# A change to a kernel

A Trainium2 kernel in raw Bass. Each change is traced through the code before it is run; then its result is given, and at the end why.

## The inputs

From the reference program:

~~~python
D_MODEL = 1024
BATCH = 1
SEQ = 512
DEPTH = 1
CHUNK = 64
MIX_WIDTH = D_MODEL
GM_WIDTH = MIX_WIDTH // 2
GM_BLOCK = 128
GM_GROUPS = 4
GM_CH = GM_WIDTH // GM_GROUPS
MLA_HEADS = 8
QK_NOPE = 64
QK_ROPE = 32
QK_DIM = QK_NOPE + QK_ROPE
V_DIM = 64
MLA_WIDTH = MLA_HEADS * V_DIM
Q_LORA = 384
KV_LORA = 256
ROPE_THETA = 10000.0
Q_BLOCK = 128
IN_COLS = 2 * GM_WIDTH + Q_LORA + KV_LORA + QK_ROPE
N_EXPERTS = 64
TOP_K = 8
N_GROUPS = 8
TOPK_GROUPS = 4
EXPERT_FF = 256
SHARED_FF = 256
ROUTED_SCALE = 2.5
EXPERT_BLOCK = 8
EPS = 1e-6
kernel_name = "hybrid_gmlp_mla_moe_adaln_trunk"
_drawn_inputs = setup_inputs
def setup_inputs(seed: int = 0) -> dict:
    key = jax.random.key(seed)
    ks = jax.random.split(key, 32)
    L, D = DEPTH, D_MODEL
    def nrm(k, shape, scale):
        return jax.random.normal(k, shape, dtype=jnp.float32) * scale
    def gain(k, shape):
        return 1.0 + 0.02 * jax.random.normal(k, shape, dtype=jnp.float32)
    offset = jax.random.randint(ks[2], (BATCH, 1), 0, 256, dtype=jnp.int32) * CHUNK
    positions = offset + jnp.arange(SEQ, dtype=jnp.int32)[None, :]
    return {
        "x": nrm(ks[0], (BATCH, SEQ, D), 1.0),
        "c": nrm(ks[1], (BATCH, D), 1.0),
        "positions": positions,
        "norm_mix_g": gain(ks[3], (L, D)),
        "norm_ffn_g": gain(ks[4], (L, D)),
        "w_ada": nrm(ks[5], (L, D, 6 * D), 0.5 * D ** -0.5),
        "b_ada": nrm(ks[6], (L, 6 * D), 0.02),
        "w_in": nrm(ks[7], (L, D, IN_COLS), D ** -0.5),
        "gm_ln_g": gain(ks[8], (L, GM_GROUPS, GM_CH)),
        "gm_ln_b": nrm(ks[9], (L, GM_GROUPS, GM_CH), 0.02),
        "gm_ws": nrm(ks[10], (L, GM_GROUPS, GM_BLOCK, GM_BLOCK), GM_BLOCK ** -0.5),
        "gm_bs": gain(ks[11], (L, GM_GROUPS, GM_BLOCK)),
        "q_a_g": gain(ks[12], (L, Q_LORA)),
        "w_q_up": nrm(ks[13], (L, Q_LORA, MLA_HEADS * QK_DIM), Q_LORA ** -0.5),
        "kv_a_g": gain(ks[14], (L, KV_LORA)),
        "w_kv_up": nrm(ks[15], (L, KV_LORA, MLA_HEADS * (QK_NOPE + V_DIM)), KV_LORA ** -0.5),
        "q_norm_g": gain(ks[16], (L, QK_DIM)),
        "k_norm_g": gain(ks[17], (L, QK_DIM)),
        "out_norm_g": gain(ks[18], (L, MIX_WIDTH)),
        "w_out": nrm(ks[19], (L, MIX_WIDTH, D), MIX_WIDTH ** -0.5),
        "w_router": nrm(ks[20], (L, D, N_EXPERTS), D ** -0.5),
        "router_bias": nrm(ks[21], (L, N_EXPERTS), 0.01),
        "w_exp_gate": nrm(ks[22], (L, N_EXPERTS, D, EXPERT_FF), D ** -0.5),
        "w_exp_up": nrm(ks[23], (L, N_EXPERTS, D, EXPERT_FF), D ** -0.5),
        "w_exp_down": nrm(ks[24], (L, N_EXPERTS, EXPERT_FF, D), EXPERT_FF ** -0.5),
        "w_sh_gate": nrm(ks[25], (L, D, SHARED_FF), D ** -0.5),
        "w_sh_up": nrm(ks[26], (L, D, SHARED_FF), D ** -0.5),
        "w_sh_down": nrm(ks[27], (L, SHARED_FF, D), SHARED_FF ** -0.5),
    }
def setup_inputs(seed=0):
    import zlib
    import numpy as np
    out = dict(_drawn_inputs(seed))
    spreads = {}
    factors = {'norm_mix_g': 4.232,
     'gm_ln_g': 27.906,
     'gm_ln_b': 32.392,
     'gm_bs': 23.117,
     'q_a_g': 8.0,
     'kv_a_g': 4.703,
     'q_norm_g': 5.923,
     'k_norm_g': 8.0,
     'out_norm_g': 3.948,
     'norm_ffn_g': 2.926}
    for name, (base, spread) in spreads.items():
        noise = np.random.default_rng([zlib.crc32(name.encode()), seed]).standard_normal(out[name].shape)
        drawn = base * np.exp(spread * noise) if base else spread * noise
        out[name] = __import__('jax').numpy.asarray(drawn.astype(out[name].dtype))
    for name, factor in factors.items():
        out[name] = (out[name] * factor).astype(out[name].dtype)
    return out
~~~

## The kernel

This version passes the check below. Parts that the changes do not touch are left out, as marked.

~~~python
from contextlib import ExitStack
import numpy as np
import concourse.bass as bass
from concourse import mybir
F32 = mybir.dt.float32
F32R = mybir.dt.float32r
I32 = mybir.dt.int32
ALU = mybir.AluOpType
ACT = mybir.ActivationFunctionType
AX = mybir.AxisListType
P = 128
KB = 1024
# ... lines 13 to 25 left out
def trunk_kernel(nc, a, out):
    S, D = a["x"].shape[1:]
    T = S // P
    C = D // P
    GW = a["gm_ln_g"].shape[1] * a["gm_ln_g"].shape[2]
    GG, GB = a["gm_ws"].shape[1:3]
    QL, KL = a["q_a_g"].shape[1], a["kv_a_g"].shape[1]
    QC, KC = QL // P, KL // P
    QD = a["q_norm_g"].shape[1]
    H = a["w_q_up"].shape[2] // QD
# ... lines 36 to 42 left out
    NE, _, FF = a["w_exp_gate"].shape[1:]
    FC = FF // P
    EG = NE // N_GROUPS
    BANK = 512
# ... lines 47 to 51 left out
    scale = float(QD) ** -0.5
    inv_freq = (1.0 / (np.float32(ROPE_THETA) ** (np.arange(0, ROPE, 2, dtype=np.float32) / np.float32(ROPE)))).astype(np.float32)
    h2_dram = nc.dram_tensor("h2_rows", [S, D + NE], F32).ap()
    out_rows = out.rearrange("b s d -> (b s) d")
    with ExitStack() as ctx:
        SLAB = 207 * KB
        ctx.enter_context(nc.sbuf_tensor("slab", [P, SLAB // 4], F32))
        base = nc.sbuf_base - SLAB
        def at(name, kb, shape, dt=F32):
# ... lines 61 to 67 stand in the diff
        w_u = at("w_u_sb", 40, [P, C, GW])
        w_v = at("w_v_sb", 56, [P, C, GW])
        w_lat = at("w_lat_sb", 72, [P, C, LAT])
        ada_w = [at(f"ada_w{i}", kb, [P, C, BANK]) for i, kb in enumerate((94, 110, 40))]
        h = at("h_sb", 126, [P, T, D])
        hT = at("hT", 143, [P, C, S])
        first_w = [at(f"first_w{i}", kb, [P, HK, D]) for i, kb in enumerate((94, 110, 167, 40))]
        acc_sh1 = at("acc_sh1", 159, [P, D])
        acc_g1 = at("acc_g1", 28, [P, D])
# ... lines 77 to 107 left out
        h2 = at("h2_sb", 143, [P, T, D])
# ... lines 109 to 114 left out
        ws_d = at("ws_d", 175.5, [P, FC, D])
# ... lines 116 to 131 left out
        lcol = at("lcol", 33.5, [P, 2])
        lmat = at("lmat", 33.75, [P, 2, MAXX])
# ... lines 134 to 145 stand in the diff
        posm = at("posm", 101, [P, T, NE])
        onehot = at("onehot", 134, [P, T, P])
        sgate = [at(f"sgate{i}", 136 + i, [P, FF]) for i in range(2)]
        hw = [at(f"hw{i}", 138 + i, [P, FF]) for i in range(2)]
        hwT = at("hwT", 140, [P, FC, P])
        hwT_high = at("hwT_high", 183, [P, FC, P], F32R)
        hwT_low = at("hwT_low", 184, [P, FC, P], F32R)
        xe = [at(f"xe{i}", kb, [P, D + NE]) for i, kb in enumerate((141.75, 146, 167, 171.25))]
        keys = at("keys", 155, [P, 2, 2, NE])
        left = at("left", 156, [P, 2 * P])
        found = at("found", 157, [P, P])
        found_T = at("found_T", 157.5, [P, P])
# ... lines 158 to 161 left out
        xeT_high = [at("xeT_high0", 151, [P, C, P], F32R)]
        xeT_low = [at("xeT_low0", 155, [P, C, P], F32R)]
# ... lines 164 to 177 left out
        epsc = small("epsc", [P, 1])
# ... lines 179 to 182 left out
        ss = small("ss", [P, T])
        lnst = small("lnst", [P, T * GG, 6])
        lnmv = small("lnmv", [P, T * GG, 2])
        latss = small("latss", [P, T, 2])
        qkss = small("qkss", [P, 2, T, H])
        oss = small("oss", [P, T, 2])
# ... lines 189 to 220 left out
        g1_col = small("g1_col", [P, C])
        ld = {n: sem("ld_" + n) for n in ("x", "c", "pos", "gmix", "gffn", "small", "ws", "wlat", "wv", "wu", "wq", "wr", "wsh", "wsd")}
# ... lines 223 to 248 stand in the diff
        (d_high_ok, d_low_ok, xe_high_ok, xe_low_ok, hwT_high_ok, hwT_low_ok, gu_mm0, st_y, bias_zero, wup_high_ok, wup_ok, latT_low_ok, wout_high_ok, wout_ok, mixT_high_ok, mixT_low_ok) = (sem(n) for n in (
            "d_high_ok", "d_low_ok", "xe_high_ok", "xe_low_ok", "hwT_high_ok", "hwT_low_ok", "gu_mm0", "st_y", "bias_zero", "wup_high_ok", "wup_ok", "latT_low_ok", "wout_high_ok", "wout_ok", "mixT_high_ok", "mixT_low_ok"))
        (oh_ok, idx_mm, idx_ok, xeT_tr, gu_mm, silu_ok, hw_ok, hwT_tr, d_mm,
# ... lines 252 to 263 stand in the diff
        def after(E, d):
            return E[0], E[1] + d
        def exists(E):
# ... lines 267 to 272 stand in the diff
        apart_sem = {"sp": sem("sp_apart"), "pool": sem("pool_apart")}
        def apart(eng, name):
# ... lines 275 to 300 left out
        lat_cuts = [(n0, min(n0 + BANK, LAT)) for n0 in range(0, LAT, BANK)]
        NL = len(lat_cuts)
# ... lines 303 to 309 stand in the diff
        @block.sync
        def _(sp):
            sp.dma_start(cT[:], a["c"].rearrange("b (p c) -> p (b c)", c=C)).then_inc(ld["c"], 16)
            w_in_v = a["w_in"][0].rearrange("(p c) n -> p c n", c=C)
            for n in range(ADA_FIRST):
                s, k0 = divmod(n, 2)
                src = w_ada_v[:, k0 * HK:(k0 + 1) * HK, s * D:(s + 1) * D]
# ... lines 317 to 321 left out
                if n == 0:
                    sp.dma_start(x[:], x_dram).then_inc(ld["x"], 16)
            sp.dma_start(w_lat[:], w_in_v[:, :, 2 * GW:]).then_inc(ld["wlat"], 16)
            sp.wait_ge(bias_zero, 1)
            for j in range(ADA_FIRST, ADA):
                i, _ = ada_buffer(j)
# ... lines 328 to 332 left out
                if j == ADA_FIRST + 4:
                    sp.wait_ge(hT_tr, 2 * T)
                    sp.dma_start(w_q[:], a["w_q_up"][0].rearrange("(p c) n -> p c n", c=QC)).then_inc(ld["wq"], 16)
                    sp.dma_start(w_kv[:], a["w_kv_up"][0].rearrange("(p c) n -> p c n", c=KC)).then_inc(ld["wq"], 16)
            sp.wait_ge(ada_dve, ADA)
            sp.dma_start(w_u[:], w_in_v[:, :, 0:GW]).then_inc(ld["wu"], 16)
            w_out_v = a["w_out"][0].rearrange("(p c) n -> p c n", c=C)
            sp.wait_ge(up_mm, 4 * T)
# ... lines 341 to 343 left out
            sp.dma_start(w_r[:], a["w_router"][0].rearrange("(p c) n -> p c n", c=C)).then_inc(ld["wr"], 16)
            sp.wait_ge(qk_ok, 2)
            sp.dma_start(gffn[:], bcast(a["norm_ffn_g"], D)).then_inc(ld["gffn"], 16)
            for t in range(T - 1):
                sp.wait_ge(h2_ok, t + 1)
                sp.dma_start(h2_dram[t * P:(t + 1) * P, 0:D], h2[:, t]).then_inc(st_h2, 16)
# ... lines 350 to 358 stand in the diff
                    sp.dma_start(w_gu[half][i][:, m], src).then_inc(ld_gu[half][i], 16)
            def load_down(e, i):
                src = a["w_exp_down"][0, bass.ds(e, 1)].rearrange("o (p c) n -> p (o c) n", c=FC)
# ... lines 362 to 376 stand in the diff
            def extra(i):
                e = sp.value_load(list_i[0:1, bass.ds(i, 1)], min_val=0, max_val=NE - 1)
                sp.wait_ge(d_mm, i + NE)
                apart(sp, "sp")
                load_gate_up(e, 0, 0)
                load_gate_up(e, 0, 1)
                load_down(e, 0)
# ... lines 384 to 386 left out
            sp.wait_ge(st_x, 16 * T)
        @block.gpsimd
        def _(pool):
            pool.memset(ones[:], 1.0).then_inc(consts, 1)
            pool.memset(epsc[:], EPS).then_inc(consts, 1)
# ... lines 392 to 469 left out
        def _(pe):
            def three_passes(dst, xh, xl, wh, wl, start, stop):
                pe.matmul(dst, xh, wh, start=start, stop=False)
                pe.matmul(dst, xh, wl, start=False, stop=False)
                return pe.matmul(dst, xl, wh, start=False, stop=stop)
# ... lines 475 to 612 left out
            for t in range(T):
                tokens = slice(t * P, (t + 1) * P)
                for m in range(2):
                    i = 2 * t + m
                    cols = slice(m * BANK, (m + 1) * BANK)
# ... lines 618 to 653 left out
            def shared_down(t):
# ... lines 655 to 659 left out
                for m in range(2):
                    for j in range(FC):
                        last = pe.matmul(bank[shared_banks(t)[m]][:], hwT[:, j, :], ws_d[:, j, m * BANK:(m + 1) * BANK], start=(j == 0), stop=(j == FC - 1))
                last.then_inc(sd_mm, 1)
            def indices(e, n):
                pe.wait_ge(oh_ok, n + 1)
                for t in range(T):
                    last = pe.matmul(bank[6][:, 0:2], onehot[:, t, :], pay[:, t, bass.ds(e, 1), :].rearrange("p o c -> p (o c)"), start=(t == 0), stop=(t == T - 1))
# ... lines 668 to 686 stand in the diff
                wait(pe, hwT_low_ok, n)
# ... lines 688 to 706 stand in the diff
            shared_gu(1)
# ... lines 708 to 711 left out
            pe.wait_ge(sco_ok, 1)
# ... lines 713 to 717 left out
            last.then_inc(pos_mm, 1)
            shared_hT(0)
            pe.wait_ge(ld["wsd"], 16)
# ... lines 721 to 740 left out
            pe.wait_ge(lmat_ok, 1)
            pe.matmul(bank[6][:, 0:2 * MAXX], ones[0:MAXX, :], lmat[0:MAXX], start=True, stop=True).then_inc(list_mm, 1)
            pe.wait_ge(sh_ok, T)
            def step(E):
                hidden_T(E[1] % 2, num(E))
                if exists(after(E, 1)) and not first(E):
# ... lines 747 to 762 stand in the diff
            act.dma_start(posi[:], a["positions"].rearrange("b (t p) -> p (b t)", p=P), allow_slow_non_contiguous=True).then_inc(ld["pos"], 16)
            act.dma_start(gmix_col[:], a["norm_mix_g"].rearrange("l (p c) -> p (l c)", c=C)).then_inc(ld["gmix"], 16)
            for s in range(2):
                act.dma_start(b_col[s][:], a["b_ada"][:, s * D:(s + 1) * D].rearrange("l (p c) -> p (l c)", c=C)).then_inc(ld["gmix"], 16)
            act.wait_ge(ld["c"], 16)
            act.activation(cact[:], cT[:], ACT.Silu).then_inc(silu_c, 1)
            def copy_mod(j):
                act.wait_ge(ada_mm, j - ADA_FIRST + 1)
                act.copy(mod[:, j // 2, j % 2 * BANK:(j % 2 + 1) * BANK], bank[j % 2][:]).then_inc(mod_ok, 1)
            act.wait_ge(ld["x"], 16)
            for t in range(T):
                last = act.activation(h[:, t], x[:, t], ACT.Square, accum_out=ss[:, t:t + 1])
            last.then_inc(ss_ok, 1)
# ... lines 776 to 782 stand in the diff
                for half in range(2):
                    act.wait_ge(hT_tr, 2 * t + half + 1)
                    act.copy(hT[:, half * 4:half * 4 + 4, t * P:(t + 1) * P], bank[4 + (2 * t + half) % 4][:].rearrange("p (c n) -> p c n", c=4)).then_inc(hT_raw, 1)
# ... lines 786 to 793 left out
            act.wait_ge(ang_ok, 1)
            act.activation(sin[:], ang[:], ACT.Sin).then_inc(trig_ok, 1)
            act.activation(cos[:], turns[:], ACT.Sin).then_inc(trig_ok, 1)
            def load_smalls():
# ... lines 798 to 810 left out
                for dst, src in smalls:
                    act.dma_start(dst, src, allow_slow_non_contiguous=True).then_inc(ld["small"], 16)
            for t in range(T):
                for m, (n0, n1) in enumerate(lat_cuts):
                    i = t * NL + m
                    act.wait_ge(proj_mm, i + 1)
                    act.copy(lat[:, t, n0:n1], bank[2 + i % 4][:, 0:n1 - n0]).then_inc(proj_ok, 1)
                    if t and m == 0:
                        copy_mod(ADA_FIRST + t - 1)
                if t == 0:
# ... lines 821 to 829 stand in the diff
            last.then_inc(latn_ok, 1)
            act.wait_ge(ld["wq"], 32)
            act.wait_ge(proj_mm, V0)
            for high, _, whole in ups:
                act.copy(high, whole).then_inc(wup_high_ok, 1)
            def gelu(dst, i, t):
                act.wait_ge(proj_mm, i + 1)
                act.activation(dst[:, t, :], bank[2 + i % 4][:, 0:GW], ACT.Gelu).then_inc(proj_ok, 1)
# ... lines 838 to 840 left out
            for c in range(QC + KC):
                act.wait_ge(latT_tr, c + 1)
                gain = qa_g[:, c:c + 1] if c < QC else kva_g[:, c - QC:c - QC + 1]
                if c == 0:
                    act.wait_ge(ld["small"], 16 * NSMALL)
# ... lines 846 to 852 stand in the diff
                for m in range(4):
                    i = 4 * t + m
                    act.wait_ge(up_mm, i + 1)
                    if m < 2:
                        act.copy(q[:, t, m * HH:(m + 1) * HH, :], bank[i % 8][:, 0:HH * QD].rearrange("p (h d) -> p h d", h=HH)).then_inc(up_ok, 1)
                    else:
                        src = bank[i % 8][:].rearrange("p (h d) -> p h d", h=HH)
                        act.copy(k[:, t, (m - 2) * HH:(m - 1) * HH, 0:NOPE], src[:, :, 0:NOPE])
                        act.copy(vv[:, t, (m - 2) * HH:(m - 1) * HH, :], src[:, :, NOPE:KVD]).then_inc(up_ok, 1)
                for s, z in enumerate((q, k)):
                    if t:
                        act.wait_ge(ssq_ok, 2 * (t - 1) + s + 1)
# ... lines 865 to 871 stand in the diff
            for i in range(4 * T):
                s, r = divmod(i, 2 * T)
                t, half = divmod(r, 2)
                act.wait_ge(qkT_tr, i + 1)
                if s and r == 0:
                    act.wait_ge(gate_ok, GG)
                act.copy((qT, kT)[s][0:QD, half * 4:half * 4 + 4, t * P:(t + 1) * P], bank[2 + i % 4][0:QD, :].rearrange("p (h n) -> p h n", h=4)).then_inc(qkT_ok, 1)
            def exponential(i):
                t, hd = divmod(i, H)
                act.wait_ge(nmax_ok, i + 1)
                if i >= NPB:
                    act.wait_ge(pT_tr, i - NPB + 1)
                act.activation(prob[i % NPB][:, 0:(t + 1) * P], bank[i % NSB][:, 0:(t + 1) * P], ACT.Exp, bias=nmax[:, t, hd:hd + 1],
                               accum_out=den[:, t, hd:hd + 1]).then_inc(exp_ok, 1)
            def prob_copy(i):
                t, hd = divmod(i, H)
                act.wait_ge(pT_tr, i + 1)
                if i >= NPB:
                    act.wait_ge(av_mm, i - NPB + 1)
                act.copy(probT[i % NPB][:, 0:(t + 1) * P], bank[NSB + i % NTB][:, 0:(t + 1) * P]).then_inc(pT_ok, 1)
            exponential(0)
            for i in range(NI):
                if i + 1 < NI:
# ... lines 895 to 902 stand in the diff
            for c in range(C):
                act.wait_ge(mixT_tr, c + 1)
# ... lines 905 to 911 stand in the diff
                if t == 1:
                    std2(T - 1)
                for half in range(2):
                    i = 2 * t + half
                    act.wait_ge(h2T_tr, i + 1)
                    act.copy(h2T[:, half * 4:half * 4 + 4, t * P:(t + 1) * P], bank[4 + i % 2][:].rearrange("p (c n) -> p c n", c=4)).then_inc(h2T_ok, 1)
            act.wait_ge(rt_mm, 1)
            act.wait_ge(st_h2, 16 * T)
            act.activation(sco[:], bank[6][:, 0:T * NE].rearrange("p (t e) -> p t e", t=T), ACT.Sigmoid).then_inc(sco_ok, 1)
            def shared_silu(t):
                act.wait_ge(sgu_mm, t + 1)
                if t >= 2:
                    act.wait_ge(shw_ok, t - 1)
                act.activation(sgate[t % 2][:], bank[4 + t % 2][:, 0:FF], ACT.Silu).then_inc(ssilu_ok, 1)
            def shared_hT_copy(t):
                act.wait_ge(shT_tr, t + 1)
                if t:
                    act.wait_ge(sd_mm, t)
                act.copy(hwT[:], bank[7][:, 0:FC * P].rearrange("p (j n) -> p j n", j=FC)).then_inc(shT_ok, 1)
# ... lines 931 to 951 stand in the diff
                act.activation(sgate[i][:], bank[2 + i][:, 0:FF], ACT.Silu).then_inc(silu_ok, 1)
            def hidden_high(n):
                act.wait_ge(hwT_tr, n + 1)
# ... lines 955 to 963 stand in the diff
                row_weights(E)
                rows_high(E[1] % 2, num(E))
            act.wait_ge(h2_ok, T)
# ... lines 967 to 986 left out
            def step(E):
                E1, E2 = after(E, 1), after(E, 2)
# ... lines 989 to 1010 left out
        def _(dve):
# ... lines 1012 to 1016 left out
            def first_block(n):
# ... lines 1018 to 1031 left out
                if k0:
                    ins.then_inc(col_ok, 1)
                    dve.wait_ge(col_ok, s + 1)
                dve.engine_nop().then_inc(ada_dve, 1)
            dve.wait_ge(silu_c, 1)
            first_block(0)
            dve.wait_ge(ld["pos"], 16)
            dve.wait_ge(consts, 5)
# ... lines 1040 to 1043 left out
            for piece in TWO_PI:
                link(dve.scalar_tensor_tensor(ang[:], turns[:], -piece, ang[:], ALU.mult, ALU.add))
# ... lines 1046 to 1053 stand in the diff
            dve.wait_ge(col_mm, 1)
            dve.tensor_tensor(sh1_col[:], bank[0][:, 0:C], b_col[0][:], ALU.add)
            dve.wait_ge(col_mm, 2)
            link(dve.tensor_tensor(g1_col[:], bank[1][:, 0:C], b_col[1][:], ALU.add))
            dve.scalar_tensor_tensor(g1_col[:], g1_col[:], 1.0, gmix_col[:], ALU.add, ALU.mult).then_inc(g1_ok, 1)
            dve.wait_ge(g1_ok, 1)
# ... lines 1060 to 1062 left out
            def ada_block(j):
# ... lines 1064 to 1066 left out
                if n >= 3:
                    dve.wait_ge(ada_mm, n - 2)
# ... lines 1069 to 1074 left out
                ins.then_inc(acc_ok, 1)
                dve.wait_ge(acc_ok, n + 1)
                dve.engine_nop().then_inc(ada_dve, 1)
            def lat_sums(t):
# ... lines 1079 to 1083 left out
                else:
                    last.then_inc(stats_ok, 1)
            ada_block(ADA_FIRST)
            for t in range(T):
                ada_block(ADA_FIRST + 1 + t)
                lat_sums(t)
# ... lines 1090 to 1097 stand in the diff
                dve.wait_ge(wup_high_ok, i + 1)
                dve.tensor_tensor(low, whole, high.bitcast(F32), ALU.subtract).then_inc(wup_ok, 1)
            for c in range(QC + KC):
                dve.wait_ge(latT_ok, c + 1)
# ... lines 1102 to 1106 left out
                    last = dve.bn_stats(lnst[:, t * GG + g, :], v[:, t, g * P:(g + 1) * P])
            link(last)
# ... lines 1109 to 1115 stand in the diff
                for g in range(GG):
                    s = t * GG + g
                    last = dve.tensor_scalar(v[:, t, g * P:(g + 1) * P], v[:, t, g * P:(g + 1) * P], lnmv[:, s, 0:1], lnmv[:, s, 1:2], ALU.subtract, ALU.mult)
            link(last)
            link(dve.tensor_tensor(v[:], v[:], ln_g[:].unsqueeze(1).to_broadcast([P, T, GW]), ALU.mult))
            dve.tensor_tensor(v[:], v[:], ln_b[:].unsqueeze(1).to_broadcast([P, T, GW]), ALU.add).then_inc(v_ok, 1)
            link(dve.tensor_scalar(qn_g[:], qn_g[:], scale, None, ALU.mult))
            for i in range(2 * T):
# ... lines 1124 to 1130 stand in the diff
            for s, (z, gain) in enumerate(((q, qn_g), (k, kn_g))):
                for t in range(T):
                    last = dve.tensor_tensor(z[:, t], z[:, t], qkss[:, s, t, :].unsqueeze(2).to_broadcast([P, H, QD]), ALU.mult)
                link(last)
                for t in range(T):
                    last = dve.tensor_tensor(z[:, t], z[:, t], gain[:].unsqueeze(1).to_broadcast([P, H, QD]), ALU.mult)
                link(last)
                z1, z2 = z[:, :, :, NOPE:NOPE + RH], z[:, :, :, NOPE + RH:QD]
# ... lines 1139 to 1157 left out
            def outputs(t):
                dve.wait_ge(av_mm, (t + 1) * H)
                link(dve.reciprocal(den[:, t, :], den[:, t, :]))
                dve.tensor_tensor(mixed[:, t, GW:D].rearrange("p (h d) -> p h d", h=H), bank[6 + t % 2][:].rearrange("p (h d) -> p h d", h=H),
                                  den[:, t, :].unsqueeze(2).to_broadcast([P, H, VD]), ALU.mult).then_inc(o_ok, 1)
                dve.wait_ge(o_ok, t + 1)
                for s in range(2):
                    last = dve.tensor_tensor_reduce(osq[:, s * GW:(s + 1) * GW], mixed[:, t, s * GW:(s + 1) * GW], mixed[:, t, s * GW:(s + 1) * GW], 1.0, 0.0, ALU.mult, ALU.add, oss[:, t, s:s + 1])
                if t < T - 1:
                    link(last)
                else:
                    last.then_inc(oss_ok, 1)
            dve.wait_ge(gate_ok, GG)
            for i in range(NI):
                row_max(i)
# ... lines 1173 to 1181 stand in the diff
            for c in range(C):
                dve.wait_ge(mixT_high_ok, c + 1)
                dve.scalar_tensor_tensor(mixT_low[:, c, :], bank[c % 6][:], on_g[:, c:c + 1], mixT_high[:, c, :].bitcast(F32), ALU.mult, ALU.subtract).then_inc(mixT_low_ok, 1)
            dve.wait_ge(ld["gffn"], 16)
            dve.wait_ge(mod_ok, ADA - ADA_FIRST)
            dve.scalar_tensor_tensor(mod[:, G2], mod[:, G2], 1.0, gffn[:], ALU.add, ALU.mult).then_inc(g2_ok, 1)
            dve.wait_ge(g2_ok, 1)
            def residual(t):
                for m in range(2):
                    i = 2 * t + m
                    cols = slice(m * BANK, (m + 1) * BANK)
                    dve.wait_ge(out_mm, i + 1)
                    dve.tensor_tensor(xtmp[:, cols], bank[i % 4][:], mod[:, GATE1, cols], ALU.mult).then_inc(x1_ok, 1)
                    dve.wait_ge(x1_ok, i + 1)
# ... lines 1196 to 1202 stand in the diff
            for t in range(T):
                residual(t)
                norm2(t)
            dve.wait_ge(sco_ok, 1)
            dve.wait_ge(st_h2, 16 * T)
            dve.wait_ge(h2T_tr, 2 * T)
# ... lines 1209 to 1242 left out
            def shared_hidden(t):
# ... lines 1244 to 1246 left out
                dve.tensor_tensor(hw[t % 2][:], bank[4 + t % 2][:, FF:2 * FF], sgate[t % 2][:], ALU.mult).then_inc(shw_ok, 1)
            def shared_out(t):
                dve.wait_ge(sd_mm, t + 1)
# ... lines 1250 to 1259 left out
                dve.tensor_scalar(src_x[:], bank[6][:, 0:1], BIG, None, ALU.add)
                dve.tensor_copy(slots[0][:], bank[6][:, 0:2]).then_inc(idx_ok, 1)
# ... lines 1262 to 1282 stand in the diff
                dve.scalar_tensor_tensor(hw[i][:], bank[2 + i][:, FF:2 * FF], slots[j][:, 1:2], sgate[i][:], ALU.mult, ALU.mult).then_inc(hw_ok, 1)
            def hidden_low(n):
                wait(dve, d_mm, n)
                dve.wait_ge(hwT_high_ok, n + 1)
                lowered(hwT_low[:], bank[7][:, 0:FC * P].rearrange("p (j n) -> p j n", j=FC), hwT_high[:]).then_inc(hwT_low_ok, 1)
# ... lines 1288 to 1299 stand in the diff
                rows_low(E[1] % 2, num(E))
            dve.wait_ge(key_tr, 1)
# ... lines 1302 to 1362 left out
            dve.wait_ge(list_mm, 1)
            dve.tensor_copy(list_i[:], bank[6][:, 0:2 * MAXX])
            dve.tensor_copy(list_f[:], bank[6][:, 0:2 * MAXX]).then_inc(list_ok, 1)
            def step(E):
                E1, E2 = after(E, 1), after(E, 2)
                hidden_low(num(E))
                if exists(E2) and not first(E):
                    gate_up_low_of(0, E2)
                if exists(E1):
                    hidden(E1[1] % 4, E1[1] % 2, num(E1))
                if exists(E2):
                    rows_low_of(E2)
                if exists(E2) and not first(E):
# ... lines 1376 to 1382 stand in the diff
                n = i + NE
# ... lines 1384 to 1388 left out
                gate_up_low(0, 0, n)
                gate_up_low(1, 0, n)
# ... lines 1391 to 1396 left out
def times(n, by):
    return n * by
# ... lines 1399 to 1408 left out
~~~

## The check

Each version is built for the chip and then run in the instruction-level simulator with its race detector on. The run must end, and the outputs must be finite and agree with the reference within bounds. A version can fail by a data race, a semaphore race, a deadlock, NaN or inf, wrong values, a read of memory that it has not written, or a refusal by the build. The simulator fills memory that was never written with NaN and refuses most reads of bytes that still belong to an earlier tile. The race detector takes semaphore waits and drains, with what follows from them, as order. Queue order serves between TensorE's matmuls and transposes, except in the row-tile case below; on another engine it does not order a compute instruction's write after an earlier compute instruction's read, whatever the distance. It also counts as data races, when nothing orders them, two engines on one PSUM bank and 32-partition quadrant, reads included; two matmuls from different row tiles of one tiling mode into one bank and quadrant; and two Pool instructions in which different Q7 cores both read or both write the same 16 partitions, the cores being counted from each operand's start partition. A wait on an engine's compute instruction covers its earlier compute instructions. Most reads of SBUF or PSUM bytes last written under another tensor's name are refused, padding included.

## Change 1, to the kernel above

~~~diff
--- before.py
+++ after.py
@@ -61,7 +61,8 @@
             return nc.alloc_sbuf_tensor_at(name, shape, dt, offset=base + int(kb * KB))
         def sem(name):
             return ctx.enter_context(nc.semaphore(name))
-        bank = [ctx.enter_context(nc.psum_tensor(f"bank{i}", [P, BANK], F32)) for i in range(8)]
+        twin = [ctx.enter_context(nc.psum_tensor(f"bank{i}", [P, 2 * BANK], F32)) for i in range(4)]
+        bank = [twin[i // 2][:, i % 2 * BANK:(i % 2 + 1) * BANK] for i in range(8)]
         x = at("x_sb", 0, [P, T, D])
         mod = at("mod_rows", 16, [P, 6, D])
         GATE1, SH2, G2, GATE2 = 2, 3, 4, 5
@@ -134,12 +135,14 @@
         ltmp = at("ltmp", 35, [P, 3 * NE])
         eblk = at("eblk", 32, [P, 2, 3, NE])
         HC = C // 2
-        w_gu = [[at(f"w_gu{half}_{i}", 40 + 16 * half + 8 * i, [P, 2, HC, FF]) for i in range(2)] for half in range(2)]
-        w_d = [at(f"w_d{i}", 72 + 8 * i, [P, FC, D]) for i in range(2)]
+        GU_AT = ((40, 48, 24, 0), (56, 64, 102, 8))
+        D_AT = (72, 80, 120, 175.5)
+        w_gu = [[at(f"w_gu{half}_{i}", kb, [P, 2, HC, FF]) for i, kb in enumerate(GU_AT[half])] for half in range(2)]
+        w_d = [at(f"w_d{i}", kb, [P, FC, D]) for i, kb in enumerate(D_AT)]
+        gu_low = [[at(f"gu_low{half}_{i}", kb, [P, 2, HC, FF], F32R) for i, kb in enumerate(GU_AT[half])] for half in range(2)]
+        d_low = [at(f"d_low{i}", kb, [P, FC, D], F32R) for i, kb in enumerate(D_AT)]
         gu_high = [at(f"gu_high{half}", kb, [P, 2, HC, FF], F32R) for half, kb in enumerate((16, 88))]
-        gu_low = [at(f"gu_low{half}", kb, [P, 2, HC, FF], F32R) for half, kb in enumerate((24, 102))]
         d_high = at("d_high", 112, [P, FC, D], F32R)
-        d_low = at("d_low", 120, [P, FC, D], F32R)
         oute = [at(f"oute{i}", 159 + 4 * i, [P, D]) for i in range(2)]
         pay = at("pay", 96, [P, T, NE, 2])
         selm = at("selm", 100, [P, T, NE])
@@ -223,26 +226,26 @@
         ld_ada = [sem(f"ld_ada{i}") for i in range(3)]
         ld_first = [ld_ada[0], ld_ada[1], sem("ld_first2"), ld_ada[2], sem("ld_first3")]
         ld_wout = [sem("ld_wout0"), sem("ld_wout1")]
-        (consts, dve_step, pool_step, silu_c, rs_ok, col_ok, col_mm, ada_dve, acc_ok, ada_mm, mod_ok, g1_ok,
+        (consts, dve_step, pool_step, silu_c, col_ok, col_mm, ada_dve, acc_ok, ada_mm, mod_ok, g1_ok,
          g2_ok, ss_ok, std_ok, h_ok, hT_tr, hT_raw, hT_ok, wsT_tr, wsT_ok, proj_mm, proj_ok) = (sem(n) for n in (
-            "consts", "dve_step", "pool_step", "silu_c", "rs_ok", "col_ok", "col_mm", "ada_dve", "acc_ok", "ada_mm",
+            "consts", "dve_step", "pool_step", "silu_c", "col_ok", "col_mm", "ada_dve", "acc_ok", "ada_mm",
             "mod_ok", "g1_ok", "g2_ok", "ss_ok", "std_ok", "h_ok", "hT_tr", "hT_raw", "hT_ok", "wsT_tr", "wsT_ok", "proj_mm", "proj_ok"))
-        (stats_ok, vstats_ok, vstd_ok, lstd_ok, lrstd_ok, latn_ok, latT_tr, latT_ok, v_ok, gate_mm, gate_ok, kpe_ok, up_mm, up_ok, sq_ok,
-         ssq_ok, qstd_ok, ang_ok, trig_ok, qk_ok, qkT_tr, qkT_ok) = (sem(n) for n in (
-            "stats_ok", "vstats_ok", "vstd_ok", "lstd_ok", "lrstd_ok", "latn_ok", "latT_tr", "latT_ok", "v_ok", "gate_mm", "gate_ok", "kpe_ok",
-            "up_mm", "up_ok", "sq_ok", "ssq_ok", "qstd_ok", "ang_ok", "trig_ok", "qk_ok", "qkT_tr", "qkT_ok"))
-        (s_mm, nmax_ok, exp_ok, pT_tr, pT_ok, av_mm, o_ok, mix_v, oss_ok, ostd_ok, orstd_ok, mix_ok, mixT_tr, out_mm,
-         x1_ok, ss2_ok, std2_ok, h2_ok, st_h2, h2T_tr, h2T_ok, rt_mm, sco_ok, selm_ok, pos_mm, lmat_ok, list_mm,
+        (stats_ok, vstats_ok, rstd_ok, latn_ok, latT_tr, latT_ok, v_ok, gate_mm, gate_ok, kpe_ok, up_mm, up_ok, sq_ok,
+         ssq_ok, ang_ok, trig_ok, qk_ok, qkT_tr, qkT_ok) = (sem(n) for n in (
+            "stats_ok", "vstats_ok", "rstd_ok", "latn_ok", "latT_tr", "latT_ok", "v_ok", "gate_mm", "gate_ok", "kpe_ok",
+            "up_mm", "up_ok", "sq_ok", "ssq_ok", "ang_ok", "trig_ok", "qk_ok", "qkT_tr", "qkT_ok"))
+        (s_mm, nmax_ok, exp_ok, pT_tr, pT_ok, av_mm, o_ok, mix_v, oss_ok, mix_ok, mixT_tr, out_mm,
+         x1_ok, ss2_ok, h2_ok, st_h2, h2T_tr, h2T_ok, rt_mm, sco_ok, selm_ok, pos_mm, lmat_ok, list_mm,
          list_ok) = (sem(n) for n in (
-            "s_mm", "nmax_ok", "exp_ok", "pT_tr", "pT_ok", "av_mm", "o_ok", "mix_v", "oss_ok", "ostd_ok", "orstd_ok", "mix_ok",
-            "mixT_tr", "out_mm", "x1_ok", "ss2_ok", "std2_ok", "h2_ok", "st_h2", "h2T_tr", "h2T_ok", "rt_mm",
+            "s_mm", "nmax_ok", "exp_ok", "pT_tr", "pT_ok", "av_mm", "o_ok", "mix_v", "oss_ok", "mix_ok",
+            "mixT_tr", "out_mm", "x1_ok", "ss2_ok", "h2_ok", "st_h2", "h2T_tr", "h2T_ok", "rt_mm",
             "sco_ok", "selm_ok", "pos_mm", "lmat_ok", "list_mm", "list_ok"))
         flip_set, key_ok, key_tr, found_ok, found_tr, foundT_ok, flip_mm, src_ok, wts_ok, st_w, w_ok = (sem(n) for n in (
             "flip_set", "key_ok", "key_tr", "found_ok", "found_tr", "foundT_ok", "flip_mm", "src_ok", "wts_ok", "st_w", "w_ok"))
         (sgu_mm, ssilu_ok, shw_ok, shT_tr, shT_ok, sd_mm, sh_ok) = (sem(n) for n in (
             "sgu_mm", "ssilu_ok", "shw_ok", "shT_tr", "shT_ok", "sd_mm", "sh_ok"))
-        ld_gu = [[sem(f"ld_gu{half}_{i}") for i in range(2)] for half in range(2)]
-        ld_d = [sem("ld_d0"), sem("ld_d1")]
+        ld_gu = [[sem(f"ld_gu{half}_{i}") for i in range(4)] for half in range(2)]
+        ld_d = [sem(f"ld_d{i}") for i in range(4)]
         ld_xe = [sem(f"ld_xe{i}") for i in range(4)]
         gu_high_ok = [sem("gu_high0_ok"), sem("gu_high1_ok")]
         gu_low_ok = [sem("gu_low0_ok"), sem("gu_low1_ok")]
@@ -252,12 +255,11 @@
          oute_ok, st_x, posx_ok) = (sem(n) for n in (
             "oh_ok", "idx_mm", "idx_ok", "xeT_tr", "gu_mm", "silu_ok", "hw_ok", "hwT_tr", "d_mm",
             "oute_ok", "st_x", "posx_ok"))
+        STD_X, STD_LAT, STD_V, STD_QK, STD_OUT, STD_X2 = 1, 3, 4, 5, 6, 7
+        RSTD_X, RSTD_LAT, RSTD_OUT = 1, 2, 3
         def num(E, d=0):
             m, r = E
             return r + d if m is None else m * 4 + (r + d)
-        def pairs(E, d=0):
-            m, r = E
-            return r // 2 + 1 + d if m is None else m * 2 + (r // 2 + 1 + d)
         def fours(E):
             m, r = E
             return r // 4 + 1 if m is None else m + (r // 4 + 1)
@@ -267,6 +269,8 @@
             return E[0] is not None or E[1] < NE
         def first(E):
             return E[0] is None and E[1] == 0
+        def unrolled(E, r):
+            return E[0] is None and E[1] == r
         def wait(eng, s, value):
             if not isinstance(value, int) or value > 0:
                 eng.wait_ge(s, value)
@@ -303,7 +307,7 @@
         V0 = T * NL
         U0 = V0 + T
         NI = T * H
-        EXTRA0 = NE // 2
+        EXTRA0 = NE // 4
         HW = HC // 2
         ups = [(w_q_high[:], w_q_low[:], w_q[:])] + [(w_kv_high[c][:], w_kv_low[:, c], w_kv[:, c]) for c in range(KC)]
         block = ctx.enter_context(nc.Block())
@@ -350,9 +354,6 @@
             sp.wait_ge(out_mm, 2 * T)
             for dst, name in ((ws_g, "w_sh_gate"), (ws_u, "w_sh_up")):
                 sp.dma_start(dst[:], a[name][0].rearrange("(p c) n -> p c n", c=C)).then_inc(ld["wsh"], 16)
-            sp.wait_ge(h2_ok, T)
-            sp.dma_start(h2_dram[(T - 1) * P:T * P, 0:D], h2[:, T - 1]).then_inc(st_h2, 16)
-            sp.dma_start(ws_d[:], a["w_sh_down"][0].rearrange("(p c) n -> p c n", c=FC)).then_inc(ld["wsd"], 16)
             def load_gate_up(e, i, half):
                 for m, w in enumerate(("w_exp_gate", "w_exp_up")):
                     src = a[w][0, bass.ds(e, 1)].rearrange("o (p c) n -> p (o c) n", c=C)[:, half * HC:(half + 1) * HC, :]
@@ -362,15 +363,24 @@
                 for j in range(FC):
                     sp.dma_start(w_d[i][:, j], src[:, j]).then_inc(ld_d[i], 16)
             def down_step(E):
-                wait(sp, d_low_ok, num(E, -1))
+                wait(sp, d_mm, num(E, -3))
                 apart(sp, "sp")
-                load_down(num(E), E[1] % 2)
+                load_down(num(E), E[1] % 4)
             def step(E):
+                if unrolled(E, 2):
+                    sp.wait_ge(h2_ok, T)
+                    sp.dma_start(h2_dram[(T - 1) * P:T * P, 0:D], h2[:, T - 1]).then_inc(st_h2, 16)
+                    sp.dma_start(ws_d[:], a["w_sh_down"][0].rearrange("(p c) n -> p c n", c=FC)).then_inc(ld["wsd"], 16)
+                if unrolled(E, 3):
+                    sp.wait_ge(sgu_mm, T)
+                    down_step((None, 2))
+                    sp.wait_ge(st_x, 16 * T)
+                    sp.wait_ge(sd_mm, T)
                 for half in range(2):
-                    wait(sp, gu_low_ok[half], num(E, -1))
+                    wait(sp, (gu_mm0, gu_mm)[half], num(E, -3))
                     apart(sp, "sp")
-                    load_gate_up(num(E), E[1] % 2, half)
-                if not (E[0] is None and E[1] == 0):
+                    load_gate_up(num(E), E[1] % 4, half)
+                if not (unrolled(E, 0) or unrolled(E, 3)):
                     down_step(after(E, -1))
             every_expert(sp, step)
             down_step((None, NE - 1))
@@ -668,19 +678,19 @@
                 last.then_inc(idx_mm, 1)
             def rows_T(b, loads, n):
                 pe.wait_ge(ld_xe[b], loads)
-                wait(pe, xe_high_ok, times(n, 2))
-                wait(pe, xe_low_ok, times(n, 2))
+                wait(pe, xe_high_ok, n)
+                wait(pe, xe_low_ok, n)
                 for c in range(C):
                     last = pe.transpose(bank[c // 4][:, c % 4 * P:(c % 4 + 1) * P], xe[b][:, c:D:C], ident[:])
                 last.then_inc(xeT_tr, 1)
-            def gate_up(i, n, before):
-                pe.wait_ge(xe_low_ok, times(n, 2) + 2)
+            def gate_up(i, slot, n, before):
+                pe.wait_ge(xe_low_ok, n + 1)
                 wait(pe, hw_ok, before)
                 for half in range(2):
                     pe.wait_ge(gu_low_ok[half], n + 1)
                     for c in range(HC):
                         last = three_passes(bank[2 + i][:], xeT_high[i][:, half * HC + c, :], xeT_low[i][:, half * HC + c, :],
-                                            gu_high[half][:, :, c, :], gu_low[half][:, :, c, :], half == 0 and c == 0, half == 1 and c == HC - 1)
+                                            gu_high[half][:, :, c, :], gu_low[half][slot][:, :, c, :], half == 0 and c == 0, half == 1 and c == HC - 1)
                     last.then_inc((gu_mm0, gu_mm)[half], 1)
             def hidden_T(i, n):
                 pe.wait_ge(hw_ok, n + 1)
@@ -688,19 +698,19 @@
                 for j in range(FC):
                     last = pe.transpose(bank[7][:, j * P:(j + 1) * P], hw[i][:, j::FC], ident[:])
                 last.then_inc(hwT_tr, 1)
-            def down(n):
+            def down(slot, n):
                 pe.wait_ge(d_low_ok, n + 1)
                 pe.wait_ge(hwT_low_ok, n + 1)
                 wait(pe, oute_ok, n)
                 for m in range(2):
                     cols = slice(m * BANK, (m + 1) * BANK)
                     for j in range(FC):
-                        last = three_passes(bank[4 + m][:], hwT_high[:, j, :], hwT_low[:, j, :], d_high[:, j, cols], d_low[:, j, cols], j == 0, j == FC - 1)
+                        last = three_passes(bank[4 + m][:], hwT_high[:, j, :], hwT_low[:, j, :], d_high[:, j, cols], d_low[slot][:, j, cols], j == 0, j == FC - 1)
                 last.then_inc(d_mm, 1)
             def rows_T_of(E):
                 rows_T(E[1] % 4, times(fours(E), 16), num(E))
             def gate_up_of(E):
-                gate_up(E[1] % 2, num(E), num(E, -1))
+                gate_up(E[1] % 2, E[1] % 4, num(E), num(E, -1))
             pe.wait_ge(ld["wsh"], 32)
             pe.wait_ge(x1_ok, 2 * T)
             shared_gu(0)
@@ -747,16 +757,16 @@
                     gate_up_of(after(E, 1))
                 if exists(after(E, 2)):
                     rows_T_of(after(E, 2))
-                down(num(E))
+                down(E[1] % 4, num(E))
             every_expert(pe, step)
             def extra(i):
                 e = pe.value_load(list_i[0:1, bass.ds(i, 1)], min_val=0, max_val=NE - 1)
                 n = i + NE
                 indices(e, i)
                 rows_T(0, i * 16 + 16 * (NE // 4 + 1), n)
-                gate_up(0, n, n)
+                gate_up(0, 0, n, n)
                 hidden_T(0, n)
-                down(n)
+                down(0, n)
             extra_blocks(pe, extra)
         @block.scalar
         def _(act):
@@ -776,7 +786,7 @@
             act.wait_ge(ss_ok, 1)
             act.wait_ge(consts, 2)
             act.activation(ss[:], ss[:], ACT.Sqrt, bias=epsc[:], scale=1.0 / D).then_inc(std_ok, 1)
-            act.wait_ge(rs_ok, 1)
+            act.wait_ge(rstd_ok, RSTD_X)
             def normed(t):
                 act.activation(h[:, t], x[:, t], ACT.Copy, scale=ss[:, t:t + 1]).then_inc(h_ok, 1)
             def hT_copy(t):
@@ -821,9 +831,9 @@
                     load_smalls()
             copy_mod(ADA_FIRST + T - 1)
             act.wait_ge(stats_ok, 1)
-            act.activation(latss[:, :, 0], latss[:, :, 0], ACT.Sqrt, bias=epsc[:], scale=1.0 / QL).then_inc(lstd_ok, 1)
-            act.activation(latss[:, :, 1], latss[:, :, 1], ACT.Sqrt, bias=epsc[:], scale=1.0 / KL).then_inc(lstd_ok, 1)
-            act.wait_ge(lrstd_ok, 1)
+            act.activation(latss[:, :, 0], latss[:, :, 0], ACT.Sqrt, bias=epsc[:], scale=1.0 / QL).then_inc(std_ok, 1)
+            act.activation(latss[:, :, 1], latss[:, :, 1], ACT.Sqrt, bias=epsc[:], scale=1.0 / KL).then_inc(std_ok, 1)
+            act.wait_ge(rstd_ok, RSTD_LAT)
             for t in range(T):
                 for s, (n0, n1) in enumerate(((0, QL), (QL, QL + KL))):
                     last = act.activation(lat[:, t, n0:n1], lat[:, t, n0:n1], ACT.Copy, scale=latss[:, t, s:s + 1])
@@ -846,7 +856,7 @@
                     act.wait_ge(ada_dve, ADA)
                 act.activation(latT_high[:, c, :], bank[2 + c][:], ACT.Copy, scale=gain).then_inc(latT_ok, 1)
             act.wait_ge(vstats_ok, 1)
-            act.activation(lnmv[:, :, 1], lnmv[:, :, 1], ACT.Sqrt, bias=epsc[:]).then_inc(vstd_ok, 1)
+            act.activation(lnmv[:, :, 1], lnmv[:, :, 1], ACT.Sqrt, bias=epsc[:]).then_inc(std_ok, 1)
             act.wait_ge(kpe_ok, T)
             HH = H // 2
             for t in range(T):
@@ -865,7 +875,7 @@
                     act.wait_ge(up_ok, 4 * t + 2 * s + 2)
                     act.activation(sq[:, s], z[:, t], ACT.Square).then_inc(sq_ok, 1)
             act.wait_ge(ssq_ok, 2 * T)
-            act.activation(qkss[:], qkss[:], ACT.Sqrt, bias=epsc[:], scale=1.0 / QD).then_inc(qstd_ok, 1)
+            act.activation(qkss[:], qkss[:], ACT.Sqrt, bias=epsc[:], scale=1.0 / QD).then_inc(std_ok, 1)
             act.wait_ge(g1_ok, 1)
             for t in range(T):
                 gelu(u, U0 + t, t)
@@ -895,8 +905,8 @@
                     exponential(i + 1)
                 prob_copy(i)
             act.wait_ge(oss_ok, 1)
-            act.activation(oss[:], oss[:], ACT.Sqrt, bias=epsc[:], scale=1.0 / GW).then_inc(ostd_ok, 1)
-            act.wait_ge(orstd_ok, 1)
+            act.activation(oss[:], oss[:], ACT.Sqrt, bias=epsc[:], scale=1.0 / GW).then_inc(std_ok, 1)
+            act.wait_ge(rstd_ok, RSTD_OUT)
             for t in range(T):
                 last = act.activation(mixed[:, t, GW:D], mixed[:, t, GW:D], ACT.Copy, scale=oss[:, t, 1:2])
             last.then_inc(mix_ok, 1)
@@ -905,7 +915,7 @@
                 act.activation(mixT_high[:, c, :], bank[c % 6][:], ACT.Copy, scale=on_g[:, c:c + 1]).then_inc(mixT_high_ok, 1)
             def std2(t):
                 act.wait_ge(ss2_ok, t + 1)
-                act.activation(ss[:, t:t + 1], ss[:, t:t + 1], ACT.Sqrt, bias=epsc[:], scale=1.0 / D).then_inc(std2_ok, 1)
+                act.activation(ss[:, t:t + 1], ss[:, t:t + 1], ACT.Sqrt, bias=epsc[:], scale=1.0 / D).then_inc(std_ok, 1)
             for t in range(T - 1):
                 std2(t)
             for t in range(T):
@@ -931,21 +941,18 @@
             def gate_up_high(half, i, loads, n):
                 act.wait_ge(ld_gu[half][i], loads)
                 wait(act, (gu_mm0, gu_mm)[half], n)
-                for m in range(2):
-                    act.copy(gu_high[half][:, m], w_gu[half][i][:, m]).then_inc(gu_high_ok[half], 1)
+                act.copy(gu_high[half][:], w_gu[half][i][:]).then_inc(gu_high_ok[half], 1)
             def down_high(i, loads, n):
                 act.wait_ge(ld_d[i], loads)
                 wait(act, d_mm, n)
-                for m in range(2):
-                    act.copy(d_high[:, m], w_d[i][:, m]).then_inc(d_high_ok, 1)
+                act.copy(d_high[:], w_d[i][:]).then_inc(d_high_ok, 1)
             def row_weights(E):
                 b = E[1] % 4
                 act.wait_ge(ld_xe[b], times(fours(E), 16))
                 act.copy(slots[b][:, 1:2], xe[b][:, bass.ds(num(E, D), 1)]).then_inc(w_ok, 1)
             def rows_high(i, n):
                 act.wait_ge(xeT_tr, n + 1)
-                for m in range(2):
-                    act.copy(xeT_high[i][:, m * HC:(m + 1) * HC, :], bank[m][:].rearrange("p (c n) -> p c n", c=HC)).then_inc(xe_high_ok, 1)
+                act.copy(xeT_high[i][:], twin[0][:].rearrange("p (c n) -> p c n", c=C)).then_inc(xe_high_ok, 1)
             def silu(i, n, free):
                 act.wait_ge(gu_mm, n + 1)
                 wait(act, hw_ok, free)
@@ -955,9 +962,9 @@
                 wait(act, d_mm, n)
                 act.copy(hwT_high[:], bank[7][:, 0:FC * P].rearrange("p (j n) -> p j n", j=FC)).then_inc(hwT_high_ok, 1)
             def gate_up_high_of(half, E):
-                gate_up_high(half, E[1] % 2, times(pairs(E), 32), num(E))
+                gate_up_high(half, E[1] % 4, times(fours(E), 32), num(E))
             def down_high_of(E):
-                down_high(E[1] % 2, times(pairs(E), 16 * FC), num(E))
+                down_high(E[1] % 4, times(fours(E), 16 * FC), num(E))
             def rows_high_of(E):
                 if not (E[0] is None and E[1] < 2):
                     act.wait_ge(gu_mm, num(E, -1))
@@ -1046,8 +1053,8 @@
             link(dve.tensor_scalar(ang[:], ang[:], PI_BELOW, -PI_BELOW, ALU.min, ALU.max))
             link(dve.scalar_tensor_tensor(turns[:], ang[:], -1.0, ang[:], ALU.mult, ALU.max))
             dve.tensor_scalar(turns[:], turns[:], -1.0, float(np.pi / 2), ALU.mult, ALU.add).then_inc(ang_ok, 1)
-            dve.wait_ge(std_ok, 1)
-            dve.reciprocal(ss[:], ss[:]).then_inc(rs_ok, 1)
+            dve.wait_ge(std_ok, STD_X)
+            dve.reciprocal(ss[:], ss[:]).then_inc(rstd_ok, 1)
             for n in range(1, ADA_FIRST):
                 first_block(n)
             dve.wait_ge(ld["gmix"], 48)
@@ -1090,8 +1097,8 @@
                 if t == 2:
                     dve.wait_ge(wsT_tr, 1)
                     dve.tensor_copy(ws_raw[:], bank[6][:].rearrange("p (g n) -> p g n", g=GG)).then_inc(wsT_ok, 1)
-            dve.wait_ge(lstd_ok, 2)
-            dve.reciprocal(latss[:], latss[:]).then_inc(lrstd_ok, 1)
+            dve.wait_ge(std_ok, STD_LAT)
+            dve.reciprocal(latss[:], latss[:]).then_inc(rstd_ok, 1)
             for j in range(ADA_FIRST + T + 1, ADA):
                 ada_block(j)
             for i, (high, low, whole) in enumerate(ups):
@@ -1109,7 +1116,7 @@
             for i in range(T * GG):
                 last = dve.bn_aggr(lnmv[:, i, :], lnst[:, i, :])
             last.then_inc(vstats_ok, 1)
-            dve.wait_ge(vstd_ok, 1)
+            dve.wait_ge(std_ok, STD_V)
             link(dve.reciprocal(lnmv[:, :, 1], lnmv[:, :, 1]))
             dve.wait_ge(ld["small"], 16 * NSMALL)
             for t in range(T):
@@ -1124,7 +1131,7 @@
                 t, s = divmod(i, 2)
                 dve.wait_ge(sq_ok, i + 1)
                 dve.tensor_reduce(qkss[:, s, t, :], sq[:, s], AX.X, ALU.add).then_inc(ssq_ok, 1)
-            dve.wait_ge(qstd_ok, 1)
+            dve.wait_ge(std_ok, STD_QK)
             link(dve.reciprocal(qkss[:], qkss[:]))
             dve.wait_ge(trig_ok, 2)
             dve.wait_ge(ssq_ok, 2 * T)
@@ -1173,9 +1180,9 @@
                 if i % H == 3 and i > H:
                     outputs(i // H - 1)
             outputs(T - 1)
-            dve.wait_ge(ostd_ok, 1)
-            dve.reciprocal(oss[:], oss[:]).then_inc(orstd_ok, 1)
-            dve.wait_ge(orstd_ok, 1)
+            dve.wait_ge(std_ok, STD_OUT)
+            dve.reciprocal(oss[:], oss[:]).then_inc(rstd_ok, 1)
+            dve.wait_ge(rstd_ok, RSTD_OUT)
             for t in range(T):
                 last = dve.tensor_scalar(mixed[:, t, 0:GW], mixed[:, t, 0:GW], oss[:, t, 0:1], None, ALU.mult)
             last.then_inc(mix_v, 1)
@@ -1196,7 +1203,7 @@
                     link(dve.tensor_tensor(x[:, t, cols], x[:, t, cols], xtmp[:, cols], ALU.add))
                 dve.tensor_tensor_reduce(h2[:, t], x[:, t], x[:, t], 1.0, 0.0, ALU.mult, ALU.add, ss[:, t:t + 1]).then_inc(ss2_ok, 1)
             def norm2(t):
-                dve.wait_ge(std2_ok, t + 1)
+                dve.wait_ge(std_ok, STD_X2 + t)
                 link(dve.reciprocal(ss[:, t:t + 1], ss[:, t:t + 1]))
                 link(dve.scalar_tensor_tensor(h2[:, t], x[:, t], ss[:, t:t + 1], mod[:, G2], ALU.mult, ALU.mult))
                 dve.tensor_tensor(h2[:, t], h2[:, t], mod[:, SH2], ALU.add).then_inc(h2_ok, 1)
@@ -1262,21 +1269,14 @@
             def lowered(low, whole, high):
                 return dve.tensor_tensor(low, whole, high.bitcast(F32), ALU.subtract)
             def gate_up_low(half, i, n):
-                wait(dve, (gu_mm0, gu_mm)[half], n)
-                for m in range(2):
-                    dve.wait_ge(gu_high_ok[half], times(n, 2) + (m + 1))
-                    last = lowered(gu_low[half][:, m], w_gu[half][i][:, m], gu_high[half][:, m])
-                last.then_inc(gu_low_ok[half], 1)
+                dve.wait_ge(gu_high_ok[half], n + 1)
+                lowered(gu_low[half][i][:], w_gu[half][i][:], gu_high[half][:]).then_inc(gu_low_ok[half], 1)
             def down_low(i, n):
-                wait(dve, d_mm, n)
-                for m in range(2):
-                    dve.wait_ge(d_high_ok, times(n, 2) + (m + 1))
-                    last = lowered(d_low[:, m], w_d[i][:, m], d_high[:, m])
-                last.then_inc(d_low_ok, 1)
+                dve.wait_ge(d_high_ok, n + 1)
+                lowered(d_low[i][:], w_d[i][:], d_high[:]).then_inc(d_low_ok, 1)
             def rows_low(i, n):
-                for m in range(2):
-                    dve.wait_ge(xe_high_ok, times(n, 2) + (m + 1))
-                    lowered(xeT_low[i][:, m * HC:(m + 1) * HC, :], bank[m][:].rearrange("p (c n) -> p c n", c=HC), xeT_high[i][:, m * HC:(m + 1) * HC, :]).then_inc(xe_low_ok, 1)
+                dve.wait_ge(xe_high_ok, n + 1)
+                lowered(xeT_low[i][:], twin[0][:].rearrange("p (c n) -> p c n", c=C), xeT_high[i][:]).then_inc(xe_low_ok, 1)
             def hidden(j, i, n):
                 dve.wait_ge(silu_ok, n + 1)
                 wait(dve, hwT_tr, n + (-1))
@@ -1288,12 +1288,9 @@
             def out_copy(i, n, stores):
                 dve.wait_ge(d_mm, n + 1)
                 wait(dve, st_y, stores)
-                for m in range(2):
-                    cols = slice(m * BANK, (m + 1) * BANK)
-                    last = dve.tensor_tensor(oute[i][:, cols], bank[4 + m][:], mod[:, GATE2, cols], ALU.mult)
-                last.then_inc(oute_ok, 1)
+                dve.tensor_tensor(oute[i][:], twin[2][:], mod[:, GATE2], ALU.mult).then_inc(oute_ok, 1)
             def gate_up_low_of(half, E):
-                gate_up_low(half, E[1] % 2, num(E))
+                gate_up_low(half, E[1] % 4, num(E))
             def rows_low_of(E):
                 if not (E[0] is None and E[1] < 2):
                     dve.wait_ge(gu_mm, num(E, -1))
@@ -1376,7 +1373,7 @@
                     gate_up_low_of(1, E2)
                 out_copy(E[1] % 2, num(E), times(num(E, -1), 16))
                 if exists(E1):
-                    down_low(E1[1] % 2, num(E1))
+                    down_low(E1[1] % 4, num(E1))
             every_expert(dve, step)
             def extra(i):
                 e = dve.value_load(list_i[0:1, bass.ds(i, 1)], min_val=0, max_val=NE - 1)
~~~

### Trace

1. Hunks in order.
- `twin`: four PSUM tensors of two banks each; `bank[i]` becomes a half of one.
- `w_gu`, `w_d`: four slots each. `gu_low` and `d_low` lie on the same bytes as their source slots; `gu_high` and `d_high` stay single.
- Semaphores: `rs_ok`, `lrstd_ok`, `orstd_ok` merge into `rstd_ok`; `lstd_ok`, `vstd_ok`, `qstd_ok`, `ostd_ok`, `std2_ok` merge into `std_ok`. `ld_gu` and `ld_d` grow to four.
- Constants `STD_*`, `RSTD_*`; `pairs` goes, `unrolled` comes; `EXTRA0` is NE // 4.
- SP: the last h2 store and the `ws_d` load move into step 2; step 3 gains waits; slot waits use num(E, -3).
- PE: `xe_*_ok` count one per block; `gate_up` and `down` take a slot.
- ACT and DVE: single copies over both halves, renamed waits, `twin[0]` and `twin[2]` as operands.

2. Do the merged counts add up? ACT increments `std_ok` in program order: x norm 1, the two latent roots 2 and 3, `lnmv` 4, `qkss` 5, `oss` 6, then `std2` 7 to 10. DVE waits 1, 3, 4, 5, 6 and `STD_X2 + t` = 7 to 10. DVE increments `rstd_ok` to 1, 2, 3, and the waits are `RSTD_X`, `RSTD_LAT`, `RSTD_OUT`. Each semaphore has one incrementing engine. The counts agree.

3. Are the two-bank operands legal? `twin[0][:]` is 1024 fp32, 4 KiB, banks 0 and 1, read by ACT and by DVE. The Trainium skill's advanced engine details say that one instruction may read several PSUM banks. `out_copy` takes `twin[2]` (banks 4, 5) and `mod[:, GATE2]`, so only one input comes from PSUM. Each matmul still targets one bank. DVE's `rows_low` waits `xe_high_ok` n + 1, which the ACT read of the same banks carries, so the two do not meet. PE's next `rows_T` waits both `xe_high_ok` and `xe_low_ok` at n. Closed.

4. Is the in-place lowering ordered? `gate_up_high` reads `w_gu[half][i]` and increments `gu_high_ok`; DVE waits n + 1, then writes `gu_low[half][i]` over its own first input, element for element. PE waits `gu_low_ok[half]` n + 1 and reads under the `gu_low` name. ACT rewrites `gu_high` for n after `gu_mm0` or `gu_mm` reaches n, which implies that the matmul and therefore the low pass of n - 1 have ended. DVE's removed `gu_mm` wait guarded the old single `gu_low`; slot reuse is now guarded by SP.

5. Slot reuse. Expert 4 reuses slot 0. SP waits `(gu_mm0, gu_mm)[half]` at num - 3 = 1, meaning expert 0's matmuls on that half are done. Expert 7 waits for 4, so expert 3 is done. For down, expert 4 waits `d_mm` 1, and expert 63 waits 60, so expert 59 is done. `ld_gu[half][i]` is waited at fours × 32: expert 0 gives 32, expert 4 gives 64. `ld_d` uses fours × 32 too, with FC = 2. The extras wait from `EXTRA0` = 16 loads per slot, consistent with slot 0 having 16 users. No fault in the rotation itself.

6. Now the bytes of each slot. A gate-up slot is 2·4·256·4 = 8192 bytes, and a down slot is 2·1024·4 = 8192 bytes.
- Half 0: 40–48, 48–56, 24–32, 0–8.
- Half 1: 56–64, 64–72, 102–110, 8–16.
- Down: 72–80, 80–88, 120–128, 175.5–183.5.

7. Slot 2, half 0 at 24–32 covers `mod` rows 2 and 3, GATE1 and SH2. Their last reads are `residual` and `norm2`, and step 2 has `sp.wait_ge(h2_ok, T)` before the load. GATE2 is row 5 at 36–40 and stays untouched. Half 1 at 102–110 begins where `posm` (101, 1 KiB) ends. Other users of 102–110 may be in left-out lines.

8. Slot 3, gate-up at 0–16 covers `x`. Step 3 waits `st_x` 16·T before loading, by which time the x stores have landed. Can that wait deadlock? It needs the shared part, whose `ws_d` load was issued in step 2, and the printed part shows no demand on expert 3's weights before it. Down slot 2 at 120–128 comes after `sgu_mm` T. Nothing printed contradicts that wait as the guard for what lay there.

9. Down slot 3 at 175.5–183.5. Who else owns these bytes? `xe[3]` is at 171.25 with 1088·4 = 4352 bytes and ends at 175.5 exactly. `ws_d` occupies 175.5–183.5 and is dead after `sd_mm` T, which step 3 waits for. But `hwT_high` is `at("hwT_high", 183, [P, FC, P], F32R)`: 2·128·4 = 1024 bytes, so 183–184. The overlap is 183–183.5 KiB, 512 bytes in every partition. In `w_d[3]` that is row j = 1, columns 896–1023; in `hwT_high` it is all of j = 0.

10. Is `hwT_high` dead while `w_d[3]` lives? `hidden_high(n)` waits `hwT_tr` n + 1 and `d_mm` n, then runs `act.copy(hwT_high[:], ...)` for every expert, and PE's `down` reads it in `three_passes`. So it is live all through the loop. `ws_d` could share those bytes because its last reads come before the expert steps; the new slot cannot.

11. By hand. In step 4, SP waits `gu_mm0` 1 and `gu_mm` 1, loads gate-up of expert 4, then runs `down_step` for expert 3: its wait on `d_mm` is for 0 there, which proves nothing, and then it issues the DMA into `w_d[3]`. Meanwhile ACT does silu(0), DVE hidden(0), PE the transposes, ACT `hidden_high(0)`, and PE `down(0)` reads `hwT_high`. Nothing makes SP wait on `hwT_high_ok` or on `d_mm` 1 before this DMA, and nothing makes ACT wait on `ld_d[3]` before `hidden_high(0)`. ACT first waits on `ld_d[3]` in `down_high` for expert 3, after earlier experts' copies. The DMA write of row 1 therefore races with ACT's write, and with PE's read.

12. Could `apart(sp, "sp")` order it? Its body is left out, but its semaphores `sp_apart` and `pool_apart` concern SP and Pool, and no printed ACT line joins them. Even a full order would not save it: `hidden_high(1)` and `hidden_high(2)` overwrite the tail of `w_d[3]` before or around expert 3's `act.copy(d_high[:], w_d[i][:])`. That read would meet bytes last written under the `hwT_high` name, a refused read. Later, `d_low[3]` written by DVE for expert 3 hits `hwT_high` again.

13. Weighing. Semaphore counts, slot rotation and PSUM spans hold. The fault is the 512-byte overlap of down slot 3 with `hwT_high`. It is certain on every schedule. Whichever of the DMA write and the ACT write comes second forms an unordered pair, and that pair comes before the read that the stale-name rule would refuse. The forecast is a data race, with a refused read as the less likely first report.

Verdict before the run: it fails with a data race (chance of passing: 4 in 100).

### Result

The version read memory that it had not written, or went out of bounds.

~~~text
RuntimeError: Attempt to read data for sbuf tensor hwT_high_176 (id: 134) accessed memory that's potentially conflicting with
  - w_d3_149 (line 61, 
~~~

## Trying a fix

Steps 9 and 10 found it: the read of `hwT_high_176` meets `w_d3_149` at 183–183.5 KiB; the message is cut after line 61, the allocation helper. The repair needs 1 KiB apart from all down slots; `hwT`, unused after `shared_down`, supplies 140–141.

~~~diff
--- before.py
+++ after.py
@@ -152,5 +152,5 @@
         hw = [at(f"hw{i}", 138 + i, [P, FF]) for i in range(2)]
         hwT = at("hwT", 140, [P, FC, P])
-        hwT_high = at("hwT_high", 183, [P, FC, P], F32R)
+        hwT_high = at("hwT_high", 140, [P, FC, P], F32R)
         hwT_low = at("hwT_low", 184, [P, FC, P], F32R)
         xe = [at(f"xe{i}", kb, [P, D + NE]) for i, kb in enumerate((141.75, 146, 167, 171.25))]
~~~

`hwT_high` then fills 140–141 KiB, between `hw1` and `xe0`, and down slot 3 ends before `hwT_low` at 184. PE waits `sh_ok` T before the expert transposes, so `hwT_tr` orders the first ACT write after the last read of `hwT`; the copy replaces every byte. Left-out tensors at 140 KiB, or an early load into 102–110 or 120–128 that this fault hid, remain the risk. A pass is likely. Chance of passing: 80 in 100.

The patched version passed the check.

The run confirms that the overlap was the only fault the check reported: with `hwT_high` at 140, nothing else fails, though the patched version was not run on a chip. The patch cures the fault, adds no wait and undoes no line of the change. That `hwT` is unused after `shared_down` agrees with the printed lines; that no left-out tensor needs 140 to 141 KiB was a guess, which the run bears out.

## Why change 1 failed

The rule is the check's own: "Most reads of SBUF or PSUM bytes last written under another tensor's name are refused". Before the change, the printed lines give 183 to 183.5 KiB two owners, `ws_d` and `hwT_high`, and time kept them apart: the last reads of `ws_d` came before the first expert's `hidden_high`. A down slot has no such end.

A chip would be harmed too. By the code, PE's `down` for an expert in slot 3 reads both `hwT_high` and `d_low[3]`, which share the 512 bytes and are both written before it starts, so one has overwritten the other whatever the timing (not run on a chip).

The trace in hindsight. Steps 9 to 11 found the right bytes, slot and loop. Step 13 went wrong in ranking: it assumed that the unordered pair would be reported before the name rule. Step 12 had that rule but applied it to the read of `w_d[3]` by `act.copy(d_high[:], w_d[i][:])`; the refused read is of `hwT_high`, the other side of the pair. Since each buffer is written and read again while the other lives, a refused read comes about even with full ordering, whereas a race report rests on the pair being unordered. Step 13 called the fault certain on every schedule, and that fits the refused read too.

Step 5 stands: the patched version keeps its slot waits and passes. Step 10 is right that `ws_d` shared 183 to 183.5 safely: its last reads come in `shared_down`, which PE issues before the expert steps, and `hidden_high` waits on `hwT_tr` from a later PE transpose before it writes `hwT_high`.

To carry over. When a change gives a dead buffer's address to one that lives through the loop, add up its end in bytes and compare it with every neighbour that was safe only because the old owner was dead. Where both owners are live at once, some read meets bytes last written under the other's name in any order of the writes, and most such reads are refused; a race is reported only if the accesses are also unordered, and either report may come first.
